# A change to a kernel

A Trainium2 kernel in raw Bass. Each change is traced through the code before it is run; then its result is given, and at the end why.

## The inputs

From the reference program:

~~~python
D_MODEL = 2048
BATCH = 1
SEQ = 512
DEPTH = 1
DEC_BATCH = 8
DEC_SEQ = 4
PAST_LEN = 2048
PAGE_SIZE = 128
D_MIX = D_MODEL
N_GROUPS = 4
D_GROUP = D_MIX // N_GROUPS
HEAD_DIM = 64
N_HEADS_FOX = D_GROUP // HEAD_DIM
N_HEADS_SB = D_GROUP // HEAD_DIM
POOL_WINDOWS = (2, 4, 8, 16)
POOL_MAX = max(POOL_WINDOWS)
POOL_CH = D_GROUP // len(POOL_WINDOWS)
CONV_W = 4
LRU_BLOCKS = 8
LRU_BLOCK_DIM = D_GROUP // LRU_BLOCKS
LRU_C = 8.0
D_FF = 4 * D_MODEL
D_IN = 9 * D_GROUP + N_HEADS_FOX
QBLOCK = 128
FORGET_BIAS = 2.0
EPS = 1e-6
kernel_name = 'hybrid_pool_rglru_fox_stickbreak_step'
~~~

The reference program's inputs, by name, type and shape:

~~~text
x_prompt: float32 [1, 512, 2048]
x_sample: float32 [8, 4, 2048]
cache_fox_kv: float32 [1, 160, 128, 2, 8, 64]
cache_fox_logf: float32 [1, 160, 128, 8]
cache_sb_kv: float32 [1, 160, 128, 2, 8, 64]
state_pool: float32 [1, 8, 15, 512]
state_conv: float32 [1, 8, 3, 512]
state_lru: float32 [1, 8, 512]
page_table: int32 [8, 16]
norm1_g: float32 [1, 2048]
w_in: float32 [1, 2048, 4616]
pool_w: float32 [1, 4, 128, 128]
pool_scale: float32 [1, 512]
conv_w: float32 [1, 4, 512]
conv_b: float32 [1, 512]
lru_wa: float32 [1, 8, 64, 64]
lru_ba: float32 [1, 512]
lru_wx: float32 [1, 8, 64, 64]
lru_bx: float32 [1, 512]
lru_lambda: float32 [1, 512]
fox_bf: float32 [1, 8]
fox_q_g: float32 [1, 64]
fox_k_g: float32 [1, 64]
out_g: float32 [1, 2048]
w_out: float32 [1, 2048, 2048]
norm2_g: float32 [1, 2048]
w_up: float32 [1, 2048, 8192]
w_down: float32 [1, 8192, 2048]
~~~

## The kernel

This version passes the check below. Parts that the changes do not touch are left out, as marked.

~~~python
from contextlib import ExitStack
import numpy as np
import concourse.bass as bass
from concourse import mybir
F32 = mybir.dt.float32
F32R = mybir.dt.float32r
I32 = mybir.dt.int32
ALU = mybir.AluOpType
ACT = mybir.ActivationFunctionType
AX_X = mybir.AxisListType.X
P = 128
D_MODEL, D_GROUP, D_FF = 2048, 512, 8192
SEQ, DEC_BATCH, DEC_SEQ = 512, 8, 4
NEW = DEC_BATCH * DEC_SEQ
TOK = SEQ + NEW
HALF = TOK // 2
EXTRA = 92
THIRD = HALF - EXTRA
SPAN = HALF + EXTRA
PAGE, PAST = 128, 2048
PAGES = PAST // PAGE
POOL_PAGES = 160
HEADS, HEAD_DIM = 8, 64
PAIRS = HEADS // 2
KEYS = PAST + NEW
KT = D_MODEL // P
GT = D_GROUP // P
ROWS = 32
POOL_MAX, CONV_W = 16, 4
LRU_C = 8.0
EPS = 1e-6
MASKED = -1.0e30
CHUNK = 2048
IN_GROUPS, OUT_GROUPS, FF_CHUNKS = 9, 4, 16
C_IN = 1
C_OUT = C_IN + 4 * IN_GROUPS
C_MLP = C_OUT + 2 * OUT_GROUPS
CHUNKS = C_MLP + 8 * FF_CHUNKS
U_POOL, X_LRU, G_LRU, FQ, FK, FV, SQ, SK, SV = range(9)
Y_POOL, Y_LRU, Y_SB, Y_FOX = U_POOL, X_LRU, SQ, FQ
V_SLOTS, X_SLOTS = 4, 6
_W = [("norm1", 16), ("norm2", 16), ("out_g", 16), ("pool_scale", 4), ("conv_w", 16), ("conv_b", 4),
      ("ba", 4), ("bx", 4), ("lam", 4), ("fox_q", 1), ("fox_k", 1), ("fox_b", 1), ("head_row", 1)]
PARAM, _at = {}, 0
for _name, _n in _W:
# ... lines 46 to 53 stand in the diff
    _at += _n
N_CONST = _at
_D = [("fox_new", DEC_BATCH * NEW), ("sb_new", DEC_BATCH * NEW), ("own_head", D_GROUP), ("spread", P),
      ("after", P), ("same_row", P), ("query", DEC_SEQ)]
DCONST, _at = {}, 0
for _name, _n in _D:
    DCONST[_name] = _at
    _at += _n
N_DCONST = _at
def build_step(nc, xT, weights, w_early, params, consts, dconsts, pool_w, lru_w, state_pool,
               state_conv, state_lru, fox_k, fox_v, sb_k, sb_v, logf_cache, page_rows, page_ids,
               y_out, kv_out, logf_out, pool_p, conv_p, lru_p, pool_s, conv_s, lru_s, part):
    ctx = ExitStack()
    BASE = 16512
    A_CONST = BASE
    A_RAW = A_CONST + 8192 + 4096 + 2176
    A_PROJ = A_RAW + 6 * CHUNK * 4
    SLOT = GT * TOK * 4
    A_ACT = A_PROJ + IN_GROUPS * SLOT
    A_END = 229344
    def at(name, shape, dt, offset):
        return nc.alloc_sbuf_tensor_at(name, shape, dt, offset=offset)
    class Region:
        def __init__(self, start, end):
            self.next, self.end = start, end
        def take(self, name, shape, dt=F32):
            size = int(np.prod(shape[1:])) * 4
            t = at(name, shape, dt, self.next)
            self.next += (size + 31) // 32 * 32
            assert self.next <= self.end, (name, self.next, self.end)
            return t
    r = Region(A_CONST, A_CONST + 8192)
    const = r.take("const", [P, N_CONST])
    par = r.take("par", [P, N_PARAM])
    logit = r.take("logit", [HEADS, TOK])
    derived = r.take("derived", [P, 24])
    idx = r.take("idx", [P, 8], I32)
    ids = r.take("ids", [1, DEC_BATCH * PAGES], I32)
    stat = r.take("stat", [P, 2, 4])
    dstat = r.take("dstat", [P, 24])
# ... lines 94 to 99 stand in the diff
    for _i in (1, 0):
        w_hi[_i] = r.take(f"w_hi{_i}", [P, CHUNK], F32R)
        w_lo[_i] = r.take(f"w_lo{_i}", [P, CHUNK], F32R)
    proj = at("proj", [P, IN_GROUPS, GT, TOK], F32, A_PROJ)
    x_act = at("x_act", [P, KT, 2 * TOK], F32R, A_ACT)
    x_in = at("x_in", [P, KT, TOK], F32, A_PROJ + 5 * SLOT)
    x_sq = at("x_sq", [P, KT, TOK], F32, A_PROJ + SLOT)
    x_rs = at("x_rs", [P, TOK], F32, A_CONST + 8192 + 4096)
    r = Region(A_PROJ + FV * SLOT, A_PROJ + (FV + 1) * SLOT)
    psum_a = r.take("psum_a", [P, POOL_MAX + SEQ])
    psum_b = r.take("psum_b", [P, POOL_MAX + SEQ])
    pseq_a = r.take("pseq_a", [P, DEC_BATCH, POOL_MAX - 1 + DEC_SEQ])
    pseq_b = r.take("pseq_b", [P, DEC_BATCH, POOL_MAX - 1 + DEC_SEQ])
    pool_w_sb = r.take("pool_w_sb", [P, GT, P])
    r = Region(A_PROJ + SQ * SLOT, A_PROJ + (SQ + 1) * SLOT)
    ext_pool = r.take("ext_pool", [P, GT, DEC_BATCH, POOL_MAX - 1 + DEC_SEQ])
    pool_d = [r.take(f"pool_d{i}", [P, TOK]) for i in range(2)]
    ext_conv = r.take("ext_conv", [P, GT, DEC_BATCH, CONV_W - 1 + DEC_SEQ])
    r = Region(A_PROJ + SK * SLOT, A_PROJ + (SK + 1) * SLOT)
    lx = r.take("lx", [P, TOK])
    lr = r.take("lr", [P, TOK])
    li = r.take("li", [P, TOK])
    la = r.take("la", [P, TOK])
    r = Region(A_PROJ + SV * SLOT, A_PROJ + (SV + 1) * SLOT)
    lm = r.take("lm", [P, TOK])
    lru_w_sb = r.take("lru_w_sb", [P, 2, GT, P])
    seq_a = r.take("seq_a", [P, DEC_BATCH, DEC_SEQ + 1])
    seq_u = r.take("seq_u", [P, DEC_BATCH, DEC_SEQ + 1])
    seq_h = r.take("seq_h", [P, DEC_BATCH, DEC_SEQ + 1])
    h0 = r.take("h0", [P, GT, DEC_BATCH])
    last_h = r.take("last_h", [P, GT])
    seq_last = r.take("seq_last", [P, GT, DEC_BATCH])
    r = Region(A_PROJ + G_LRU * SLOT, A_PROJ + (G_LRU + 1) * SLOT)
    sq_tmp = r.take("sq_tmp", [P, TOK])
    rs_tmp = r.take("rs_tmp", [P, TOK])
    y_sum = r.take("y_sum", [P, TOK])
    y_rs = r.take("y_rs", [P, TOK])
    r = Region(A_RAW, A_PROJ)
# ... lines 138 to 144 stand in the diff
    v_tok = [r.take(f"v_tok{x}", [P, GT, D_GROUP]) for x in range(2)]
    q_pad = [r.take(f"q_pad{x}", [P, DEC_BATCH, PAIRS, ROWS]) for x in range(2)]
    v_new = [r.take(f"v_new{x}", [NEW, D_GROUP]) for x in range(2)]
    k_new = [r.take(f"k_new{x}", [P, PAIRS, NEW]) for x in range(2)]
    pf = [r.take(f"pf{i}", [P, SEQ]) for i in range(2)]
    pa = [r.take(f"pa{i}", [P, SEQ]) for i in range(2)]
    r = Region(A_PROJ + G_LRU * SLOT, A_PROJ + (G_LRU + 1) * SLOT)
    wo = [r.take(f"wo{i}", [P, 2 * GT, P]) for i in range(2)]
    r = Region(A_PROJ + FV * SLOT, A_PROJ + (FV + 1) * SLOT)
    ps = [r.take(f"ps{i}", [P, SEQ]) for i in range(2)]
    ptf = r.take("ptf", [P, SEQ])
    pts = r.take("pts", [P, SEQ])
    pt_new = r.take("pt_new", [NEW, P])
    r = Region(A_PROJ + SV * SLOT, A_PROJ + (SV + 1) * SLOT)
    d_p = r.take("d_p", [P, PAGE * 4 + NEW])
    d_l = r.take("d_l", [P, PAGE * 4 + NEW])
    pt_t = r.take("pt_t", [P, 4, P])
    o_own = r.take("o_own", [P, D_GROUP])
    d_r = at("d_r", [P, PAGE * 4 + NEW], F32, A_CONST + 8192 + 4096)
    hid = at("hid", [P, 2, GT, 2 * TOK], F32R, A_PROJ)
    x_res = at("x_res", [P, KT, TOK], F32, A_PROJ + 4 * SLOT)
    r = Region(A_PROJ + 8 * SLOT, A_ACT)
    n2_tmp = [r.take(f"n2_tmp{i}", [P, TOK]) for i in range(4)]
    r = Region(A_CONST + 8192, A_RAW)
    sum_tmp = [r.take(f"sum_tmp{i}", [P, TOK]) for i in range(2)]
    bank = ctx.enter_context(nc.psum_tensor("bank", [P, 8, 512], F32))
    spare = bank[:, 6:8, 0:HALF]
    def halves(x):
        return x.rearrange("p (h t) -> p h t", h=2)
    def high_of(row):
        return halves(row[:, 0:2 * SPAN])[:, :, 0:HALF]
    def low_a(row):
        return halves(row[:, 0:2 * SPAN])[:, :, HALF:SPAN]
    def low_b(row):
        return halves(row[:, 2 * SPAN:])
    def tile_of(n):
        return 3 * (n % 2)
    def cc(name, a=0, n=1):
        return const[:, CONST[name] + a:CONST[name] + a + n]
    ident, ones, same_head = cc("ident", 0, P), cc("ones", 0, P), cc("same_head", 0, P)
# ... lines 185 to 188 left out
    minus_one = const[0:1, N_CONST - 1:N_CONST]
    def sem(name):
        return ctx.enter_context(nc.semaphore(name))
    par_in = sem("par_in")
    consts_in = sem("consts_in")
# ... lines 194 to 214 left out
    act_own = sem("act_own")
    dve_own = sem("dve_own")
    pool_own = sem("pool_own")
    stage_end = sem("stage_end")
    small_in = sem("small_in")
    ext_ready = sem("ext_ready")
    src_out = sem("src_out")
    early_outs = sem("early_outs")
    lam_ln = sem("lam_ln")
    vecs_ready = sem("vecs_ready")
    conv_ready = sem("conv_ready")
    spare_mm = sem("spare_mm")
    spare_read = sem("spare_read")
    gates_in = sem("gates_in")
    gates_sig = sem("gates_sig")
    decay_act = sem("decay_act")
    mult_sq = sem("mult_sq")
    mult_ready = sem("mult_ready")
    mult_done = sem("mult_done")
    gelu_in = sem("gelu_in")
    gelu_arg = sem("gelu_arg")
    gelu_tanh = sem("gelu_tanh")
    lru_y = sem("lru_y")
    lru_states = sem("lru_states")
    pool_diff = sem("pool_diff")
    table_in = sem("table_in")
    signs_in = sem("signs_in")
    lf_rows = sem("lf_rows")
# ... lines 243 to 248 stand in the diff
    head_norm = sem("head_norm")
    q_scaled = sem("q_scaled")
    v_turned = sem("v_turned")
    v_stored = sem("v_stored")
    q_cleared = sem("q_cleared")
    outs = sem("outs")
    kv_stored = sem("kv_stored")
    q_padded = sem("q_padded")
    decay_in = sem("decay_in")
    decay_sum = sem("decay_sum")
    decay_carry = sem("decay_carry")
    decay_copied = sem("decay_copied")
    decay_ready = sem("decay_ready")
    f_score, s_score = sem("f_score"), sem("s_score")
    f_max = sem("f_max")
    f_exp = sem("f_exp")
    f_prob, s_prob = sem("f_prob"), sem("s_prob")
    s_ln = sem("s_ln")
    s_diff = sem("s_diff")
    f_pt, s_pt = sem("f_pt"), sem("s_pt")
    f_ptsb, s_ptsb = sem("f_ptsb"), sem("s_ptsb")
    f_av, s_av = sem("f_av"), sem("s_av")
    f_y, s_y = sem("f_y"), sem("s_y")
    y_sq = sem("y_sq")
    y_mm = sem("y_mm")
    y_ln = sem("y_ln")
    y_root = sem("y_root")
    y_normed = sem("y_normed")
# ... lines 277 to 313 left out
        def wait(self, n=None):
# ... lines 315 to 324 left out
    def high_part(act, c0, i=0, step=0):
# ... lines 326 to 328 left out
        nc.scalar.activation(w_hi[c0 % 2][:], w_raw[c0 % 2][:], ACT.Copy).then_inc(w_high, 1)
    def low_part(dve, c0, i=0, step=0):
        dve.wait_ge(w_high, c0 + 1 + step * i)
        nc.vector.tensor_tensor(w_lo[c0 % 2][:], w_raw[c0 % 2][:], w_hi[c0 % 2][:].bitcast(F32),
                                ALU.subtract).then_inc(w_low, 1)
    def products(base, hi, lo, row, begin, end):
        spans = [(0, 0, SPAN), (1, SPAN, SPAN), (2, 2 * SPAN, 2 * THIRD)]
        def high():
            for b, t, n in spans:
                ins = nc.tensor.matmul(bank[:, base + b, 0:n], hi, row[:, t:t + n], start=begin, stop=end)
            return ins
        def low():
            for b, t, _ in spans[:2]:
                ins = nc.tensor.matmul(bank[:, base + b, 0:HALF], lo, row[:, t:t + HALF], start=False, stop=False)
# ... lines 343 to 350 left out
    def multiply_tile(pe, c0, n, per=0, i=0, step=0, split=None, between=None):
# ... lines 352 to 375 left out
    def multiply_down(pe, c0, n, per, slot, i=0, step=0):
# ... lines 377 to 385 left out
    def copy_extra(act, out, n, done, rows=P):
        act.wait_ge(strips, done)
        b = tile_of(n)
        nc.scalar.activation(out[:, :, 0:EXTRA], bank[0:rows, b:b + 2, HALF:SPAN], ACT.Copy)
        nc.scalar.activation(out[:, :, EXTRA:], halves(bank[0:rows, b + 2, 0:2 * THIRD]), ACT.Copy).then_inc(extra, 1)
    def sum_tile(dve, out, n, per=0, i=0, rows=P):
# ... lines 392 to 394 left out
    def low_parts(row, src, s):
        x, hi = halves(src), high_of(row).bitcast(F32)
        nc.vector.tensor_tensor(low_a(row), x[:, :, 0:EXTRA], hi[:, :, 0:EXTRA], ALU.subtract)
        nc.vector.tensor_tensor(low_b(row), x[:, :, EXTRA:], hi[:, :, EXTRA:], ALU.subtract).then_inc(s, 1)
    def gained_low(row, src, gain, s):
        x, hi = halves(src), high_of(row).bitcast(F32)
        nc.vector.scalar_tensor_tensor(out=low_a(row), in0=x[:, :, 0:EXTRA], scalar=gain, in1=hi[:, :, 0:EXTRA],
                                       op0=ALU.mult, op1=ALU.subtract)
        nc.vector.scalar_tensor_tensor(out=low_b(row), in0=x[:, :, EXTRA:], scalar=gain, in1=hi[:, :, EXTRA:],
                                       op0=ALU.mult, op1=ALU.subtract).then_inc(s, 1)
# ... lines 405 to 416 left out
    def group_norm_act(act, own, src, jobs, tmp, j0, between):
        for j, (t0, n) in enumerate(jobs):
# ... lines 419 to 425 left out
            for t in range(t0, t0 + n):
                act.wait_ge(normed, t + 1)
                nc.scalar.activation(high_of(y_row(t)), halves(tmp[t % 2][:]), ACT.Copy).then_inc(y_high, 1)
# ... lines 429 to 457 left out
    def sum_channels(pe, src, j):
        if j > 0:
            pe.wait_ge(rstd, j)
        for h in range(2):
            ins = nc.tensor.matmul(spare[:, h], ones, src[:, h * HALF:h * HALF + HALF], start=True, stop=True)
# ... lines 463 to 473 left out
    UNITS = 4 * HEADS
# ... lines 475 to 487 left out
    def _(sp):
# ... lines 489 to 504 left out
        for q in range(4):
            sp.dma_start(x_in[:, 4 * q:4 * q + 4], xT[:, 4 * q:4 * q + 4]).then_inc(x_loaded[q], 16)
            if q == 0:
                sp.dma_start(const[:], consts).then_inc(consts_in, 16)
        load_chunk(sp, 1)
        for c in range(2, C_OUT):
            load_chunk(sp, c)
            if c == 4:
# ... lines 513 to 516 left out
                sp.dma_start(ext_pool[:, :, :, 0:POOL_MAX - 1], state_pool).then_inc(small_in, 16)
# ... lines 518 to 520 left out
            if c == 12:
                sp.wait_ge(scaled, 9)
                sp.dma_start(pool_p, proj[:, U_POOL, :, SEQ - POOL_MAX + 1:SEQ]).then_inc(src_out, 16)
# ... lines 524 to 531 left out
            if c == 24:
                sp.wait_ge(new_lf, 1)
                sp.wait_ge(lf_rows, 1)
                for b in range(DEC_BATCH):
                    r0 = ROWS * (b % 4) + ROWS - HEADS
                    k0 = 4 * PAGE + DEC_SEQ * b
                    sp.dma_start(decay[r0:r0 + HEADS, b // 4, k0:k0 + DEC_SEQ],
                                 logit[:, SEQ + DEC_SEQ * b:SEQ + DEC_SEQ * b + DEC_SEQ]).then_inc(decay_in, 16)
# ... lines 540 to 546 left out
        sp.dma_start(logf_out, logit[:]).then_inc(outs, 16)
# ... lines 548 to 608 left out
    def _(pool):
        own = Own(pool, pool_own)
        pool.wait_ge(par_in, 16)
        pool.wait_ge(consts_in, 16)
        pool.dma_start(idx[:], page_rows).then_inc(lf_gather, 16)
        pool.wait_ge(lf_gather, 16)
        own.then(nc.gpsimd.tensor_scalar(idx[:], idx[:], float(HEADS), par[:, PARAM["head_row"]:PARAM["head_row"] + 1],
# ... lines 616 to 618 left out
        PRE = POOL_MAX - 1
        own.then(nc.gpsimd.memset(psum_a[:, 0:POOL_MAX], 0.0))
        own.then(nc.gpsimd.memset(psum_b[:, 0:POOL_MAX], 0.0))
# ... lines 622 to 626 left out
        for g in range(GT):
# ... lines 628 to 633 left out
            own.then(nc.gpsimd.tensor_copy(psum_a[:, POOL_MAX:], u[:, 0:SEQ]))
            own.wait()
            pool.wait_ge(ext_ready, 2)
            own.then(nc.gpsimd.tensor_copy(pseq_a[:], ext_pool[:, g]))
            a, b, sa, sb_ = psum_a, psum_b, pseq_a, pseq_b
            for level in range(g + 1):
                back = 2 ** level
                own.wait()
                own.then(nc.gpsimd.tensor_tensor(b[:, POOL_MAX:], a[:, POOL_MAX:],
                                                 a[:, POOL_MAX - back:POOL_MAX + SEQ - back], ALU.add))
                lo = 2 * back - 1
                own.then(nc.gpsimd.tensor_tensor(sb_[:, :, lo:], sa[:, :, lo:], sa[:, :, lo - back:PRE + DEC_SEQ - back],
                                                 ALU.add))
                a, b, sa, sb_ = b, a, sb_, sa
            own.wait()
            own.then(nc.gpsimd.tensor_scalar(d[:, 0:SEQ], a[:, POOL_MAX:], 1.0 / w, None, ALU.mult))
            own.then(nc.gpsimd.tensor_scalar(d[:, SEQ:].rearrange("p (b t) -> p b t", b=DEC_BATCH), sa[:, :, PRE:],
                                             1.0 / w, None, ALU.mult))
            own.wait()
            own.then(nc.gpsimd.tensor_tensor(d[:, 0:POOL_MAX], a[:, POOL_MAX:2 * POOL_MAX],
                                             cc("pool_rec", g * POOL_MAX, POOL_MAX), ALU.mult))
            own.wait()
            nc.gpsimd.tensor_tensor(d[:], d[:], u, ALU.subtract).then_inc(pool_diff, 1)
        pool.wait_ge(pool_diff, GT)
        own.then(nc.gpsimd.memset(decay[:, :, 4 * PAGE:], 0.0))
        own.wait()
        for j in range(8):
            nc.gpsimd.indirect_dma_start(decay[:, j // 4, PAGE * (j % 4):PAGE * (j % 4) + PAGE], None, logf_cache,
                                         bass.IndirectOffsetOnAxis(ap=idx[:, j:j + 1], axis=0)).then_inc(lf_gather, 16)
# ... lines 663 to 668 stand in the diff
        pool.sem_inc(q_cleared, 1)
        def load_values(u):
            b, x = divmod(u, 2)
            for c in range(4):
                n = 4 * u + c
                for j in range(4):
                    page = pool.value_load(ids[0:1, PAGES * b + 4 * j + c:PAGES * b + 4 * j + c + 1], min_val=0,
                                           max_val=POOL_PAGES - 1)
                    if j == 0 and n >= V_SLOTS:
                        pool.wait_ge(d_av, n - V_SLOTS + 1)
                    pool.dma_start(v_ring[:, n % V_SLOTS, j],
                                   (fox_v, sb_v)[x][bass.ds(page, 1)].rearrange("a p n -> (a p) n")
                                   ).then_inc(v_loaded[c], 16)
        pool.wait_ge(table_in, 16)
        for u in range(2 * DEC_BATCH):
            load_values(u)
        end_stage(pool, 2)
    @block.scalar
    def _(act):
        own = Own(act, act_own)
        def f(out, in_, func, **kw):
            return nc.scalar.activation(out, in_, func, **kw)
        act.wait_ge(par_in, 16)
        high_part(act, 0)
        for t in range(KT):
            act.wait_ge(x_loaded[t // 4], 16)
            f(high_of(x_act[:, t]), halves(x_in[:, t]), ACT.Copy, scale=pcol("norm1", t)).then_inc(a_high, 1)
        def input_squares():
# ... lines 697 to 705 left out
        def forget_log():
            lf_e = rs_tmp[0:HEADS]
            act.wait_ge(scaled, 1)
            own.then(f(lf_e, logit[:], ACT.Abs, bias=par[0:HEADS, PARAM["fox_b"]:PARAM["fox_b"] + 1]))
# ... lines 710 to 738 left out
        def pool_out(g):
            act.wait_ge(src_out, 32)
            act.wait_ge(spare_mm, SPARE["pool", g] + 1)
            f(halves(proj[:, Y_POOL, g]), spare, ACT.Copy, scale=pcol("pool_scale", g)).then_inc(spare_read, 1)
        def head_square(t):
            if t == 0:
                act.wait_ge(lru_y, GT)
                act.wait_ge(scaled, 21)
            else:
                act.wait_ge(spare_mm, SPARE["head", t - 1] + 1)
            f(sq_tmp[:], proj[:, (FQ, FK)[t // 4], t % 4], ACT.Square).then_inc(head_sq, 1)
        def head_root(t):
            act.wait_ge(spare_mm, SPARE["head", t] + 1)
            if t >= 1:
                act.wait_ge(head_norm, t)
            own.then(f(halves(rs_tmp[:]), spare, ACT.Ln, scale=1.0 / HEAD_DIM, bias=EPS))
            own.wait()
            f(rs_tmp[:], rs_tmp[:], ACT.Exp, scale=-0.5).then_inc(head_rs, 1)
        def early_root(p):
            act.wait_ge(y_mm, p + 1)
            f(halves(y_rs[:]), spare, ACT.Ln, scale=1.0 / D_GROUP, bias=EPS).then_inc(y_ln, 1)
            act.wait_ge(y_ln, p + 1)
            f(y_rs[:], y_rs[:], ACT.Exp, scale=-0.5).then_inc(y_root, 1)
        for c in range(C_OUT):
            g, step = lru_step(c)
            if c + 1 < C_OUT:
                high_part(act, c + 1)
            if c == 0:
                input_squares()
            if c == 1:
# ... lines 769 to 774 stand in the diff
                gate_sigmoids(g)
            if step == 3:
                input_scale(g)
            if step == 4:
                gelu_curve(g)
            if c in POOL_AT:
                pool_out(POOL_AT[c])
            if c >= HEAD_AT:
                head_square(c - HEAD_AT)
                if c - 1 in EARLY_AT:
                    early_root(EARLY_AT.index(c - 1))
                head_root(c - HEAD_AT)
            if c == 1 + GT * G_LRU:
                act.wait_ge(new_lf, 1)
            if c == 1 + GT * SQ:
                act.wait_ge(early_outs, 2 * 16)
                act.wait_ge(conv_ready, 2 * GT)
            if c == 1 + GT * SK:
                act.wait_ge(lru_y, GT)
            if c == 1 + GT * SV:
                act.wait_ge(early_outs, 4 * 16)
            if c == 0:
                copy_extra(act, halves(logit[:]), 0, 4, HEADS)
            else:
                copy_extra(act, halves(proj[:, (c - 1) // 4, (c - 1) % 4]), c, 4 * c + 4)
            if c == 1:
                root(act, own, x_rs[:], 0, KT)
        act.wait_ge(w_high, C_OUT)
        end_stage(act, 1)
        nc.scalar.preload_act_table_set("natural_log_exp_and_others")
        def v_store(n):
            act.wait_ge(v_turned, n + 1)
            x, tt = divmod(n, 5)
            if tt < 4:
                f(v_tok[x][:, tt], bank[:, 4 + n % 4], ACT.Copy).then_inc(v_stored, 1)
            else:
# ... lines 811 to 816 stand in the diff
            act.wait_ge(s_score, i + 1)
            a = pa[i % 2][:, 0:n]
            own.then(f(a, bank[:, 1, 0:n], ACT.Abs))
            own.wait()
            own.then(f(a, a, ACT.Exp, scale=-1.0))
            own.wait()
            f(a, a, ACT.Ln, bias=1.0).then_inc(s_ln, 1)
        def prompt_exp(i):
            n = (i % 4 + 1) * P
            act.wait_ge(f_max, i + 1)
            if i >= 2:
                act.wait_ge(f_pt, i - 1)
            f(pf[i % 2][:, 0:n], bank[:, 0, 0:n], ACT.Exp, bias=stat[:, i % 2, 0:1],
              accum_out=stat[:, i % 2, 1:2]).then_inc(f_exp, 1)
        def prompt_turned(k):
            n = (k % 4 + 1) * P
            act.wait_ge(s_pt, k + 1)
            if k >= 1:
                act.wait_ge(s_av, k)
            f(pts[:, 0:n], bank[:, 2, 0:n], ACT.Copy).then_inc(s_ptsb, 1)
        def prompt_weights(i):
            n = (i % 4 + 1) * P
            act.wait_ge(s_diff, i + 1)
            if i >= 2:
                act.wait_ge(s_pt, i - 1)
            f(ps[i % 2][:, 0:n], pa[i % 2][:, 0:n], ACT.Exp).then_inc(s_prob, 1)
        def prompt_out(k):
            h, q = divmod(k, 4)
            o = HEAD_DIM * ((h + 1) % 2)
            act.wait_ge(s_av, k + 1)
            f(proj[o:o + HEAD_DIM, Y_SB, h // 2, P * q:P * q + P], bank[o:o + HEAD_DIM, 3, P:2 * P], ACT.Copy
# ... lines 848 to 866 left out
        def seq_turned(u):
# ... lines 868 to 870 left out
            own.then(f(pt_t[:], bank[:, 5].rearrange("p (j r) -> p j r", j=4), ACT.Copy))
            f(pt_new[:], bank[0:NEW, 6, 2 * P:3 * P], ACT.Copy).then_inc(d_ptsb, 1)
# ... lines 873 to 901 left out
        for t in range(KT):
# ... lines 903 to 909 left out
            f(high_of(x_act[:, t]), halves(x_res[:, t]), ACT.Copy, scale=pcol("norm2", t)).then_inc(a_high, 1)
            square_tile(act, x_res[:, t], t, n2_tmp, K_2, 0)
        def up(c0, t0, h0_, slot, k0, i=0, step=0, first=None):
            hp = step // 2
            def high(j):
                act.wait_ge(sq_in, h0_ + j + 1 + hp * i)
                f(high_of(hid[:, slot, j]), halves(n2_tmp[j % 2][:]), ACT.Copy).then_inc(hid_h, 1)
# ... lines 917 to 947 left out
    def _(dve):
# ... lines 949 to 965 left out
        def scale_rows(c):
            out = logit[:] if c == 0 else proj[:, (c - 1) // 4, (c - 1) % 4]
            dve.wait_ge(evac, 2 + c + 1)
            v.tensor_tensor(out, out, x_rs[0:HEADS] if c == 0 else x_rs[:], ALU.mult).then_inc(scaled, 1)
        PRE = CONV_W - 1
        def channel_vectors():
            own.then(v.tensor_scalar(derived[:, 0:8], par[:, PARAM["ba"]:PARAM["ba"] + 8], -1.0, None, ALU.mult))
            own.then(v.tensor_scalar(derived[:, 20:21], pcol("fox_q"), HEAD_DIM ** -0.5, None, ALU.mult))
# ... lines 974 to 981 left out
        def forget_sum():
            low = sq_tmp[0:HEADS]
            dve.wait_ge(scaled, 1)
            own.then(v.tensor_scalar(low, logit[:], par[0:HEADS, PARAM["fox_b"]:PARAM["fox_b"] + 1], 0.0,
# ... lines 986 to 988 left out
            v.tensor_tensor(logit[:], low, rs_tmp[0:HEADS], ALU.subtract).then_inc(new_lf, 1)
        def decay_sums():
            dve.wait_ge(lf_rows, 1)
            dve.wait_ge(decay_in, 16 * 8)
            for g in range(2):
                v.tensor_tensor_scan(decay[:, g], ones[:, 0:1].to_broadcast([P, 4 * PAGE + NEW]), decay[:, g], 0.0,
# ... lines 995 to 1036 left out
        def recurrence(g):
# ... lines 1038 to 1057 left out
            def row(t):
                return t[:].rearrange("p b t -> p (b t)")
            own.then(v.tensor_tensor_scan(row(seq_h), row(seq_a), row(seq_u), 0.0, ALU.mult, ALU.add))
# ... lines 1061 to 1104 left out
        for c in range(C_OUT):
# ... lines 1106 to 1118 left out
            if step == 0:
                convolve(g)
            if step == 2:
                gate_bounds(g)
            if step == 3:
                recurrence(g)
            if step == 4:
                gated_output(g)
            if c >= HEAD_AT:
                head_scale(c - HEAD_AT)
            if c in EARLY_AT:
                early_squares(EARLY_AT.index(c))
            if c - 1 in EARLY_AT:
                early_scale(EARLY_AT.index(c - 1))
            if c == 1 + GT * SK:
                dve.wait_ge(scaled, 1 + GT * SK)
                v.tensor_scalar(proj[:, SQ], proj[:, SQ], HEAD_DIM ** -0.5, None, ALU.mult).then_inc(q_scaled, 1)
            if c == 0:
                sum_tile(dve, halves(logit[:]), 0, rows=HEADS)
            else:
                sum_tile(dve, halves(proj[:, (c - 1) // 4, (c - 1) % 4]), c)
            if c == 1:
                dve.wait_ge(consts_in, 16)
                dve.wait_ge(rstd, 1)
                scale_rows(0)
            if c >= 1:
                scale_rows(c)
        dve.wait_ge(scaled, C_OUT)
# ... lines 1147 to 1154 stand in the diff
        for x in range(2):
            for h in range(2):
                o = HEAD_DIM * h
                for a in range(PAIRS):
                    src = proj[o:o + HEAD_DIM, (FQ, SQ)[x], a, SEQ:].rearrange("p (b t) -> p b t", b=DEC_BATCH)
# ... lines 1160 to 1165 stand in the diff
            dve.wait_ge(f_score, i + 1)
            v.tensor_reduce(stat[:, i % 2, 0:1], bank[:, 0, 0:n], AX_X, ALU.max, negate=True).then_inc(f_max, 1)
        def prompt_turned(k):
            n = (k % 4 + 1) * P
            dve.wait_ge(f_pt, k + 1)
            if k >= 1:
                dve.wait_ge(f_av, k)
            v.tensor_copy(ptf[:, 0:n], bank[:, 2, 0:n]).then_inc(f_ptsb, 1)
        def prompt_out(k):
            h, q = divmod(k, 4)
            o = HEAD_DIM * (h % 2)
            dve.wait_ge(f_av, k + 1)
            v.tensor_copy(proj[o:o + HEAD_DIM, Y_FOX, h // 2, P * q:P * q + P], bank[o:o + HEAD_DIM, 3, 0:P]
                          ).then_inc(f_y, 1)
        def prompt_sums(i):
            n = (i % 4 + 1) * P
            a, z = pa[i % 2][:, 0:n], bank[:, 1, 0:n]
            dve.wait_ge(s_ln, i + 1)
            own.then(v.scalar_tensor_tensor(out=a, in0=z, scalar=0.0, in1=a, op0=ALU.max, op1=ALU.add))
            own.wait()
            own.then(v.tensor_tensor_scan(pc[:, 0:n][:, ::-1], ones[:, 0:1].to_broadcast([P, n]), a[:, ::-1], 0.0,
                                          ALU.mult, ALU.add))
            own.wait()
            v.tensor_tensor(a, z, pc[:, 0:n], ALU.subtract).then_inc(s_diff, 1)
        def prompt_prob(i):
            n = (i % 4 + 1) * P
            dve.wait_ge(f_exp, i + 1)
            own.then(v.reciprocal(stat[:, i % 2, 2:3], stat[:, i % 2, 1:2]))
# ... lines 1194 to 1207 left out
        def seq_sums(u):
# ... lines 1209 to 1213 left out
            own.then(v.tensor_tensor_scan(d_r[:, ::-1], ones[:, 0:1].to_broadcast([P, SEQ + NEW]), d_l[:, ::-1], 0.0,
# ... lines 1215 to 1217 left out
            own.then(v.tensor_tensor(d_p[:, 0:SEQ], bank[:, 4], d_r[:, 0:SEQ], ALU.subtract))
            v.tensor_tensor(d_p[:, SEQ:], bank[:, 5, 0:NEW], d_r[:, SEQ:], ALU.subtract).then_inc(d_diff, 1)
        def seq_top(u):
            dve.wait_ge(d_stat, u // 2 + 1)
            own.then(v.tensor_reduce(top[:, 0:ROWS], bank[0:1, 4, 0:P].rearrange("p (j r) -> p r j", j=4), AX_X, ALU.max))
            own.wait()
            v.tensor_copy(top[:, ROWS:].rearrange("p (j r) -> p j r", j=3),
                          top[:, 0:ROWS].rearrange("p (j r) -> p j r", j=1).to_broadcast([1, 3, ROWS])).then_inc(d_top, 1)
# ... lines 1226 to 1291 left out
        def add_to_x(t, n, per=0, i=0):
# ... lines 1293 to 1349 left out
    def _(pe):
        mm = nc.tensor.matmul
        pe.wait_ge(consts_in, 16)
        def small_product(use, w, x):
# ... lines 1354 to 1361 left out
            for h in range(2):
                ins = mm(spare[:, h], w, x[:, h * HALF:h * HALF + HALF], start=True, stop=True)
# ... lines 1364 to 1372 left out
        def head_sums(t):
            pe.wait_ge(head_sq, t + 1)
            small_product(("head", t), same_head, sq_tmp)
        for c in range(C_OUT):
# ... lines 1377 to 1384 left out
            multiply_tile(pe, c, c, split=0 if c == 0 else None, between=between)
            if c == 1:
                pe.wait_ge(x_folds, 5)
                sum_channels(pe, x_sq[:, 0], 0)
            if c == DECAY_AT + 1:
                pe.wait_ge(decay_sum, 2)
                pe.wait_ge(spare_read, SPARE["x", GT - 1] + 1)
                mm(bank[:, 7, 0:2], cc("before", 0, P), decay[:, :, 4 * PAGE - 1], start=True, stop=True
                   ).then_inc(decay_carry, 1)
            if step == 0:
                decay_gate(g)
            if c in EARLY_AT:
                pe.wait_ge(y_sq, EARLY_AT.index(c) + 1)
                pe.wait_ge(head_rs, c - HEAD_AT + 1)
                for h in range(2):
                    ins = mm(spare[:, h], ones, y_sum[:, h * HALF:h * HALF + HALF], start=True, stop=True)
                ins.then_inc(y_mm, 1)
        pe.wait_ge(strips, 4 * C_OUT)
        end_stage(pe, 1)
        def turn_values(n):
            x, tt = divmod(n, 5)
            if n >= 4:
                pe.wait_ge(v_stored, n - 3)
            rows = P if tt < 4 else NEW
            for ft in range(GT):
                ins = nc.tensor.transpose(bank[0:rows, 4 + n % 4, P * ft:P * ft + P],
                                          proj[:, (FV, SV)[x], ft, P * tt:P * tt + rows], ident)
            ins.then_inc(v_turned, 1)
# ... lines 1413 to 1418 stand in the diff
        pe.wait_ge(c_ready, 1)
        pe.wait_ge(q_padded, 18)
        pe.wait_ge(decay_ready, 2)
        def scores(i):
            h, q = divmod(i, 4)
            n = P * (q + 1)
            o = [HEAD_DIM * (h % 2), HEAD_DIM * ((h + 1) % 2)]
# ... lines 1426 to 1432 stand in the diff
                rows = slice(o[x], o[x] + HEAD_DIM)
# ... lines 1434 to 1440 stand in the diff
            if x == 1:
                pe.wait_ge(f_ptsb, k + 1)
            elif k >= 1:
                pe.wait_ge(s_ptsb, k)
            src, n = (pf, ps)[x][k % 2], k % 4 + 1
            for j in range(n):
                ins = nc.tensor.transpose(bank[:, 2, P * j:P * j + P], src[:, P * j:P * j + P], ident)
            ins.then_inc((f_pt, s_pt)[x], 1)
        def weigh(k):
            h, q = divmod(k, 4)
            heads = (h, h ^ 1)
            if k >= 1:
                pe.wait_ge(f_y, k)
                pe.wait_ge(s_y, k)
            pe.wait_ge(f_ptsb, k + 1)
            pe.wait_ge(s_ptsb, k + 1)
            for j in range(q + 1):
                for x in range(2):
                    o = HEAD_DIM * (heads[x] % 2)
                    ins = mm(bank[o:o + HEAD_DIM, 3, P * x:P * x + P],
                             v_tok[x][:, j, HEAD_DIM * heads[x]:HEAD_DIM * heads[x] + HEAD_DIM],
                             (ptf, pts)[x][:, P * j:P * j + P], start=(j == 0), stop=(j == q))
                    if j == q:
                        ins.then_inc((f_av, s_av)[x], 1)
        def seq_scores(u):
            b, x = divmod(u, 2)
            s, g = b % 4, b // 4
            if u >= 1:
# ... lines 1469 to 1473 left out
            mm(new[0:3 * ROWS], ident[:, 0:3 * ROWS], mask, start=True, stop=True)
            mm(new[3 * ROWS:], ident[:, 3 * ROWS:], mask, start=True, stop=False)
            if x == 0:
                rows = slice(ROWS * s, ROWS * s + ROWS)
                mm(new[3 * ROWS:], dc("spread", 3 * ROWS, ROWS)[rows], decay[rows, g, SEQ:], start=False, stop=False)
                mm(bank[:, 4], dc("spread", 0, P)[rows], decay[rows, g, 0:SEQ], start=True, stop=False)
            for a in range(PAIRS):
                mm(new[3 * ROWS:], q_pad[x][:, b, a], k_new[x][:, a], start=False, stop=(a == 3))
            for j in range(4):
                pe.wait_ge(k_loaded[j], 64 * (u + 1))
            for a in range(PAIRS):
                for j in range(4):
                    ins = mm(bank[ROWS * j:ROWS * j + ROWS, 4], q_pad[x][:, b, a], k_ring[:, j, :, a],
                             start=(x == 1 and a == 0), stop=(a == 3))
            ins.then_inc(d_score, 1)
        def seq_turn(u):
# ... lines 1490 to 1492 left out
            for c in range(4):
                nc.tensor.transpose(bank[:, 5, P * c:P * c + P], d_p[:, P * c:P * c + P], ident)
            nc.tensor.transpose(bank[0:NEW, 6, 2 * P:3 * P], d_p[:, SEQ:], ident).then_inc(d_pt, 1)
        def seq_shift(u):
            if u % 2 == 0:
                pe.wait_ge(d_top, u // 2 + 1)
                mm(bank[:, 4, 200:201], top[:], minus_one, start=True, stop=True).then_inc(d_shift, 1)
            else:
                pe.wait_ge(d_diff, u // 2 + 1)
                mm(bank[:, 4, 200:201], dc("after", 0, P), d_r[:, 0:1], start=True, stop=True).then_inc(d_shift, 1)
        def seq_stat(u):
            pe.wait_ge(d_max, u // 2 + 1)
            pe.wait_ge(d_prob, u + 1)
            nc.tensor.transpose(bank[0:1, 4, 0:P], dstat[:, 3:4], ident).then_inc(d_stat, 1)
        def seq_sum(u):
            pe.wait_ge(d_part, u // 2 + 1)
            mm(bank[:, 4, 202:203], dc("same_row", 0, P), dstat[:, 7:8], start=True, stop=True).then_inc(d_total, 1)
        def seq_weigh(u):
            x = u % 2
            pe.wait_ge(d_ptsb, u + 1)
            for c in range(4):
                pe.wait_ge(v_loaded[c], 64 * (u + 1))
                if c == 3:
                    mm(bank[3 * ROWS:, 6], pt_new[:, 3 * ROWS:], v_new[x][:], start=False, stop=False)
                for j in range(4):
                    ins = mm(bank[ROWS * j:ROWS * j + ROWS, 6], pt_t[:, c, ROWS * j:ROWS * j + ROWS], v_ring[:, (4 * u + c) % V_SLOTS, j],
                             start=(c == 0), stop=(c == 3))
                ins.then_inc(d_av, 1)
        def seq_combine(u):
            pe.wait_ge(d_own, u + 1)
            pe.wait_ge(d_scale, u + 1)
            for a in range(PAIRS):
                ins = mm(bank[:, 6, DEC_SEQ * a:DEC_SEQ * a + DEC_SEQ], o_own[:, P * a:P * a + P], dstat[:, 12:16],
                         start=True, stop=True)
            ins.then_inc(d_comb, 1)
        def early_product(i, part_):
# ... lines 1529 to 1533 left out
            for k in (2 * part_, 2 * part_ + 1):
                y = proj[:, EARLY[k // GT], k % GT, HALF * h:HALF * h + HALF]
                ins = mm(bank[:, 7, 0:HALF], wo[t % 2][:, k], y, start=(k == 0), stop=(k == 2 * GT - 1))
# ... lines 1537 to 1574 left out
        for j in range(KT // 2):
            multiply_pair(pe, C_OUT + j, T_OUT + 2 * j, split=0 if j == 0 else None)
        def mean_square():
            pe.wait_ge(summed, K_2 + KT)
            sum_channels(pe, n2_tmp[2], J_2)
        def up(c0, t0, i=0, step=0, split=None, between=None):
            for j in range(4):
                multiply_tile(pe, c0 + j, t0 + j, step * 40 // 16, i, step, split if j == 0 else None,
                              between if j == 0 else None)
        def down(c0, t0, h0_, slot, i=0, step=0):
            pe.wait_ge(hid_l, h0_ + 4 + step // 2 * i)
            for j in range(4):
                multiply_down(pe, c0 + j, t0 + 4 * j, step * 40 // 16, slot, i, step)
        up(C_MLP, T_MLP, split=KT, between=mean_square)
        with pe.Fori(0, FF_CHUNKS // 2 - 1) as i:
            up(C_MLP + 4, T_MLP + 4, i, 16)
            down(C_MLP + 8, T_MLP + 8, 0, 0, i, 16)
            up(C_MLP + 12, T_MLP + 24, i, 16)
            down(C_MLP + 16, T_MLP + 28, 4, 1, i, 16)
        up(CHUNKS - 12, T_LAST - 20)
        down(CHUNKS - 8, T_LAST - 16, 56, 0)
        down(CHUNKS - 4, T_LAST, 60, 1)
    ctx.close()
def constants():
    c = np.zeros((P, N_CONST), np.float32)
    def put(name, a):
        c[:, CONST[name]:CONST[name] + a.shape[1]] = a
    i, j = np.indices((P, P))
# ... lines 1603 to 1612 stand in the diff
        d[:, DCONST[name]:DCONST[name] + a.shape[1]] = a
    row, b, k = np.indices((P, DEC_BATCH, NEW))
    query = row % DEC_SEQ
    mine = (k // DEC_SEQ == b) & (row // ROWS == 3)
    put_d("fox_new", np.where(mine & (k % DEC_SEQ <= query), 0, MASKED).astype(np.float32).reshape(P, -1))
    put_d("sb_new", np.where(mine & (k % DEC_SEQ < query), 0, MASKED).astype(np.float32).reshape(P, -1))
    row, c_ = np.indices((P, D_GROUP))
    put_d("own_head", (row % ROWS // DEC_SEQ == c_ // HEAD_DIM).astype(np.float32))
    put_d("spread", (i % ROWS == j // ROWS * HEADS + j % ROWS // DEC_SEQ).astype(np.float32))
    block, head = i % ROWS // HEADS, i % HEADS
    block_, head_ = j % ROWS // HEADS, j % HEADS
    put("before", ((i // ROWS == j // ROWS) & (head == head_) & (block < block_)).astype(np.float32))
    put_d("after", ((i % ROWS == j % ROWS) & (i // ROWS > j // ROWS)).astype(np.float32))
    put_d("same_row", (i % ROWS == j % ROWS).astype(np.float32))
    row, t = np.indices((P, DEC_SEQ))
    put_d("query", (row % DEC_SEQ == t).astype(np.float32))
    return c, d
def kernel(**inputs):
    from concourse import bacc
    from concourse.bass_utils import run_bass_kernel_spmd
    a = {k: np.asarray(v) for k, v in inputs.items()}
    def feature_major(x, lead):
        x = np.moveaxis(x, -1, 0)
        return np.ascontiguousarray(np.swapaxes(x.reshape((-1, P) + x.shape[1:]), 0, 1))
    x = np.concatenate([a["x_prompt"].reshape(SEQ, D_MODEL), a["x_sample"].reshape(NEW, D_MODEL)])
    def tiles(w):
        r, c = w.shape
        return w.reshape(r // P, P, c // P, P).transpose(2, 1, 0, 3).reshape(c // P, P, -1)
# ... lines 1641 to 1643 left out
    heads = np.concatenate([w_in[:, :n_log], w_in[:, n_log + HEADS:]], axis=1)
# ... lines 1645 to 1655 left out
    pad = np.zeros((P, 1), np.float32)
    pad[:HEADS, 0] = a["fox_bf"][0]
    head_row = (np.arange(P) % HEADS).astype(np.float32)[:, None]
# ... lines 1659 to 1664 left out
    def block_diagonal(w):
        out = np.zeros((P, GT, P), np.float32)
# ... lines 1667 to 1670 left out
    def cache(c):
        c = c[0]
        k = c[:, :, 0].reshape(-1, PAGE, PAIRS, 2, HEAD_DIM).transpose(0, 3, 4, 2, 1).reshape(-1, P, PAIRS * PAGE)
# ... lines 1674 to 1678 left out
    arrays = {
# ... lines 1680 to 1687 left out
        "page_rows": np.repeat(table.reshape(2, 4, 4, 4).transpose(1, 2, 0, 3).reshape(16, 8), HEADS, axis=0),
# ... lines 1689 to 1691 left out
    shapes = {
        "y_out": (P, KT, TOK), "kv_out": (4, P, GT, TOK), "logf_out": (HEADS, TOK),
        "pool_p": (P, GT, POOL_MAX - 1), "conv_p": (P, GT, CONV_W - 1), "lru_p": (P, GT),
        "pool_s": (P, GT, DEC_BATCH, POOL_MAX - 1), "conv_s": (P, GT, DEC_BATCH, CONV_W - 1),
# ... lines 1696 to 1707 left out
    kv = [tokens_major(got["kv_out"][i]).reshape(TOK, HEADS, HEAD_DIM) for i in range(4)]
# ... lines 1709 to 1718 left out
~~~

## The check

Each version is built for the chip and then run in the instruction-level simulator with its race detector on. The run must end, and the outputs must be finite and agree with the reference within bounds. A version can fail by a data race, a semaphore race, a deadlock, NaN or inf, wrong values, a read of memory that it has not written, or a refusal by the build. The simulator fills memory that was never written with NaN and refuses most reads of bytes that still belong to an earlier tile.

## Change 1, to the kernel above

~~~diff
--- before.py
+++ after.py
@@ -46,8 +46,8 @@
     PARAM[_name] = _at
     _at += _n
 N_PARAM = _at
-_K = [("ident", P), ("ones", P), ("same_head", P), ("fox_mask", P), ("sb_mask", P),
-      ("pool_rec", GT * POOL_MAX), ("before", P), ("minus_one", 1)]
+_K = [("ident", P), ("ones", P), ("same_head", P), ("diagonal", P + 1),
+      ("two_rows", HEADS), ("pool_rec", GT * POOL_MAX), ("before", P), ("minus_one", 1)]
 CONST, _at = {}, 0
 for _name, _n in _K:
     CONST[_name] = _at
@@ -94,6 +94,9 @@
     top = r.take("top", [1, P])
     r.end += 4096
     decay = r.take("decay", [P, 2, PAGE * 4 + NEW])
+    ident_r = r.take("ident_r", [P, P], F32R)
+    diagonal_r = r.take("diagonal_r", [P, P + 1], F32R)
+    two_rows_r = r.take("two_rows_r", [P, HEADS], F32R)
     r = Region(A_RAW, A_PROJ)
     w_raw = [r.take(f"w_raw{i}", [P, CHUNK]) for i in range(2)]
     w_hi, w_lo = [None, None], [None, None]
@@ -138,7 +141,7 @@
     k_ring = r.take("k_ring", [P, 4, 4, PAIRS, PAGE])
     dconst = r.take("dconst", [P, N_DCONST])
     pc = r.take("pc", [P, SEQ])
-    c_prompt = r.take("c_prompt", [HEADS, SEQ])
+    c_prompt = r.take("c_prompt", [ROWS + HEADS, SEQ], F32R)
     xh = [r.take(f"xh{i}", [P, HALF]) for i in range(X_SLOTS)]
     r = Region(A_ACT, A_END)
     v_ring = r.take("v_ring", [P, V_SLOTS, 4, D_GROUP])
@@ -243,6 +246,10 @@
     lf_gather = sem("lf_gather")
     lf_ln = sem("lf_ln")
     new_lf = sem("new_lf")
+    const_round = sem("const_round")
+    c_cleared = sem("c_cleared")
+    c_sum = sem("c_sum")
+    c_high = sem("c_high")
     c_ready = sem("c_ready")
     head_sq = sem("head_sq")
     head_rs = sem("head_rs")
@@ -663,6 +670,7 @@
         pool.wait_ge(lf_gather, 16 * 9)
         pool.sem_inc(lf_rows, 1)
         end_stage(pool, 1)
+        nc.gpsimd.memset(c_prompt[:].bitcast(F32), 0.0).then_inc(c_cleared, 1)
         for x in range(2):
             own.then(nc.gpsimd.memset(q_pad[x][:], 0.0))
         own.wait()
@@ -769,6 +777,11 @@
                 softplus_lam()
             if c == 2:
                 forget_log()
+            if c == 4:
+                act.wait_ge(consts_in, 16)
+                f(ident_r[:], ident, ACT.Copy)
+                f(diagonal_r[:], cc("diagonal", 0, P + 1), ACT.Copy)
+                f(two_rows_r[:], cc("two_rows", 0, HEADS), ACT.Copy).then_inc(const_round, 1)
             if step == 1:
                 gate_exps(g)
             if step == 2:
@@ -811,6 +824,10 @@
                 f(v_new[x][:], bank[0:NEW, 4 + n % 4], ACT.Copy).then_inc(v_stored, 1)
         for n in range(10):
             v_store(n)
+            if n == 4:
+                act.wait_ge(c_cleared, 1)
+                act.wait_ge(c_sum, 1)
+                f(c_prompt[0:HEADS], pc[0:HEADS], ACT.Copy).then_inc(c_high, 1)
         act.wait_ge(kv_stored, 16 * 3)
         def prompt_logs(i):
             n = (i % 4 + 1) * P
@@ -1147,8 +1164,8 @@
         dve.wait_ge(lru_states, 2 * GT)
         end_stage(dve, 1)
         dve.wait_ge(new_lf, 1)
-        v.tensor_tensor_scan(c_prompt[:], ones[0:HEADS, 0:1].to_broadcast([HEADS, SEQ]), logit[:, 0:SEQ], 0.0,
-                             ALU.mult, ALU.subtract).then_inc(c_ready, 1)
+        v.tensor_tensor_scan(pc[0:HEADS], ones[0:HEADS, 0:1].to_broadcast([HEADS, SEQ]), logit[:, 0:SEQ], 0.0,
+                             ALU.mult, ALU.subtract).then_inc(c_sum, 1)
         dve.wait_ge(head_norm, 8)
         dve.wait_ge(q_scaled, 1)
         dve.wait_ge(q_cleared, 1)
@@ -1160,6 +1177,9 @@
                     r0 = 8 * a + DEC_SEQ * h
                     v.tensor_copy(q_pad[x][o:o + HEAD_DIM, :, a, r0:r0 + DEC_SEQ], src).then_inc(q_padded, 1)
             v.tensor_copy(k_new[x][:], proj[:, (FK, SK)[x], :, SEQ:]).then_inc(q_padded, 1)
+        dve.wait_ge(c_sum, 1)
+        dve.wait_ge(c_high, 1)
+        v.tensor_tensor(c_prompt[ROWS:], pc[0:HEADS], c_prompt[0:HEADS].bitcast(F32), ALU.subtract).then_inc(c_ready, 1)
         dve.wait_ge(kv_stored, 16 * 3)
         def prompt_max(i):
             n = (i % 4 + 1) * P
@@ -1413,6 +1433,7 @@
         for n in range(10):
             turn_values(n)
         pe.wait_ge(signs_in, 16)
+        pe.wait_ge(const_round, 1)
         pe.wait_ge(v_stored, 10)
         pe.wait_ge(head_norm, 8)
         pe.wait_ge(q_scaled, 1)
@@ -1426,7 +1447,8 @@
             s = [bank[:, x, 0:n] for x in range(2)]
             if i >= 1:
                 pe.wait_ge(f_exp, i)
-            mm(s[0], ident[0:HEADS, h:h + 1].to_broadcast([HEADS, P]), c_prompt[:, 0:n], start=True, stop=False)
+            mm(s[0], two_rows_r[0:ROWS + HEADS, h:h + 1].to_broadcast([ROWS + HEADS, P]), c_prompt[:, 0:n],
+               start=True, stop=False)
             if i >= 1:
                 pe.wait_ge(s_diff, i)
             for x in range(2):
@@ -1434,7 +1456,7 @@
                 mm(s[x], proj[rows, (FQ, SQ)[x], h // 2, P * q:P * q + P], proj[rows, (FK, SK)[x], h // 2, 0:n],
                    start=(x == 1), stop=False)
             for x in range(2):
-                mm(s[x][:, P * q:n], ident, cc(("fox_mask", "sb_mask")[x], 0, P), start=False, stop=True
+                mm(s[x][:, P * q:n], ident_r[:], diagonal_r[:, x:x + P], start=False, stop=True
                    ).then_inc((f_score, s_score)[x], 1)
         def turn(k, x):
             pe.wait_ge((f_prob, s_prob)[x], k + 1)
@@ -1603,10 +1625,12 @@
     put("ident", (i == j).astype(np.float32))
     put("ones", np.ones((P, P), np.float32))
     put("same_head", (i // HEAD_DIM == j // HEAD_DIM).astype(np.float32))
-    put("fox_mask", np.where(j <= i, 0, MASKED).astype(np.float32))
-    put("sb_mask", np.where(j < i, 0, MASKED).astype(np.float32))
+    row, key = np.indices((P, P + 1))
+    put("diagonal", np.where(key <= row, 0, MASKED).astype(np.float32))
     _, g, t = np.indices((P, GT, POOL_MAX))
     put("pool_rec", (1.0 / np.minimum(2 ** (g + 1), t + 1)).astype(np.float32).reshape(P, -1))
+    row, h = np.indices((P, HEADS))
+    put("two_rows", (row % ROWS == h).astype(np.float32))
     put("minus_one", np.full((P, 1), -1, np.float32))
     d = np.zeros((P, N_DCONST), np.float32)
     def put_d(name, a):
~~~

### Trace

1. The hunks, in order.
- `_K`: `fox_mask` and `sb_mask` give way to `diagonal` (129 columns) and `two_rows` (8).
- New F32R tiles `ident_r` [128,128], `diagonal_r` [128,129], `two_rows_r` [128,8] after `decay`.
- `c_prompt` goes from [8,512] F32 to [40,512] F32R.
- New semaphores `const_round`, `c_cleared`, `c_sum`, `c_high`.
- Pool: memset of `c_prompt` after stage 1.
- Act, `c == 4`: three copies into the F32R tiles, the last incrementing `const_round`.
- Act, after `v_store(4)`: copy `pc[0:8]` to `c_prompt[0:8]`.
- DVE: the scan now writes `pc[0:8]` and increments `c_sum`.
- DVE: subtract into `c_prompt[32:40]`, incrementing `c_ready`.
- PE: wait on `const_round`.
- PE: the bias matmul uses `two_rows_r` over 40 rows.
- PE: the mask matmul uses `ident_r` and `diagonal_r[:, x:x+P]`.
- Host: the two new tables.

2. Does the constant region hold the new tiles? `N_CONST` = 384 + 129 + 8 + 64 + 128 + 1 = 714, or 2856 B, rounded to 2880. `N_PARAM` = 48 + 4 + 16 + 16 + 4 = 88, or 352 B. Then `logit` 2176, `derived` 96, `idx` 32, `ids` 512, `stat` 32, `dstat` 96, `top` 512. The sum is 6688. `decay` takes 2·544·4 = 4352, reaching 11040. `ident_r` spans 11040–11552, `diagonal_r` (516, rounded to 544) ends at 12096, and `two_rows_r` ends at 12128. The limit is 8192 + 4096 = 12288, so the assert holds with 160 B spare.

3. Who else lives in those bytes? `x_rs` and `d_r` start at 12288, above them. `sum_tmp` is taken from `Region(A_CONST + 8192, A_RAW)`: 8192–10368 and 10368–12544, so `sum_tmp[1]` covers all three new tiles. It covered `decay` (old end 7168 + 4352 = 11520) as well. `decay` is read in `seq_scores`, and the new tiles are read only in the prompt `scores`. The uses of `sum_tmp` and the order of those calls are left out. No printed line writes `sum_tmp` during the attention stage.

4. Does `c_prompt` grow? Region size is `prod(shape[1:])·4` = 2048 B in both versions, so `xh` keeps its address. Only partitions 8–39 of those bytes are newly used, and no other tile of this region claims them.

5. Who held those bytes before the memset? The region is `A_RAW`, the bytes of `w_raw`, `w_hi` and `w_lo`. The memset stands after `end_stage(pool, 1)`. PE reaches its `end_stage` after `pe.wait_ge(strips, 4 * C_OUT)`, Act after `act.wait_ge(w_high, C_OUT)`. The body of `end_stage` is left out. The scan into `pc`, in the same region, follows `end_stage(dve, 1)` and `new_lf`, at the place where the old scan wrote this region. Pool's neighbour instructions write `q_pad`, a different tile in `A_ACT`.

6. The order of writes to `c_prompt`. The memset increments `c_cleared` on the instruction itself. Act waits `c_cleared >= 1` and `c_sum >= 1`, copies, and increments `c_high`. DVE waits `c_sum`, which covers its own read of `pc` after its own scan, and then `c_high`. That orders its write of rows 32–39 after Act's copy and, through Act's wait, after the memset. PE waits `c_ready >= 1` before `scores`. Rows 8–31 hold the zeros of the memset, so all 40 rows read by the matmul are written.

7. Is `pc` overwritten early? `prompt_sums` scans into `pc[:, 0:n]` on DVE after `s_ln >= i + 1`. `s_ln` follows `s_score`, which PE increments after waiting `c_ready`, and `c_ready` follows both readers of `pc[0:8]`. The write-after-read is ordered by that chain.

8. Can the new waits close a cycle? Act at n = 4 needs `c_cleared` (Pool, right after stage 1) and `c_sum` (DVE, after stage 1 and `new_lf`). Neither depends on `v_stored`. `v_store(4)` needs `v_turned >= 5`, and `turn_values(4)` needs `v_stored >= 1`, already given. DVE waits for `c_high` after the `q_pad` copies, which need `q_cleared`, `head_norm` and `q_scaled`, none from Act's second stage. PE's `const_round` comes from stage 1. Each new semaphore gets one increment and is waited at 1, so no wait is ambiguous.

9. The three Act copies at `c == 4`. They read `const` after `consts_in >= 16` and write three disjoint tiles. Only the third increments `const_round`. The Trainium skill, "PSUM — Partial Sum Buffer", states that the ScalarE queue is strict FIFO and that an update attached to an engine instruction fires on its completion. Besides that, many later Act instructions with their own increments (`extra`, `v_stored >= 10`) lie before the first PE read. The stage-1 tenants near these bytes are `decay` (ends at 11040) and `x_rs` (starts at 12288), both clear of them.

10. Is the subtract legal? Both inputs, `pc[0:8]` and `c_prompt[0:8]`, start at partition 0. The Trainium skill, "VectorE: DVE Perf Modes", says the back end compares the start partitions of the SBUF inputs and refuses when they differ; here they agree, and the two-quadrant hang condition is not met. The output starts at partition 32, a quadrant start, with 8 partitions. The same page models inputs and outputs with separate start quadrants, a differing output only holding the instruction.

11. The bias values. `two_rows[row, h]` = 1 where `row % 32 == h`, so within rows 0–39 column h has ones at h and 32 + h. For h = 0: rows 0, 32; h = 3: rows 3, 35; h = 7: rows 7, 39. The product is high[h] + low[h] = `pc[h]`, the old bias. Both operands start at partition 0 with K = 40, M = 128, and n = 128, 256, 384, 512, within one bank. `start=True` still opens bank 0.

12. The masks. For x = 0, column j is `key = j`, open where j <= row: the old `fox_mask`. For x = 1, `key = j + 1`, open where j + 1 <= row, that is j < row: the old `sb_mask`. Columns 1–128 lie within 129. 0 and 1 are exact after rounding, and a rounded −1e30 still masks; the sum stays finite. Flags and increments are unchanged.

13. The F32R operand forms. The bias matmul has a stationary operand with free step 0, a form the old line used in F32, now in F32R with 40 rows. The mask operand for x = 1 starts 4 bytes into its tile, which meets the element-size alignment rule for a 4-byte type; its count, 128, is even. Its producers are Act and DVE writes typed F32R, like `high_part` and `low_part`, except rows 8–31, written as F32 zeros through `bitcast(F32)`. On further limits for F32R operands, or on a memset through a bitcast as their producer, the Trainium skill does not say. This remains a build risk that the printed lines neither prove nor close.

14. Weighing. Space fits by 160 B, every new read has a writer, the waits form no cycle, and the values match the old ones. No printed line shows a certain fault. The open risks are a refusal over the F32R operand forms (step 13) and the unseen uses of `sum_tmp` (step 3). The riskiest new access is PE's read of all 40 rows of `c_prompt`, written by three engines; it is closed by `pe.wait_ge(c_ready, 1)` at the end of the chain `c_cleared`, `c_high`, `c_ready`. The version is expected to pass.

Verdict before the run: it passes the check (chance of passing: 66 in 100).

### Result

The version failed with a data race.

~~~text
PsumBankConflict: PSUM bank conflict (core 0): PE WRITE(bank) and the earlier PE WRITE(bank) both use PSUM bank 0, partitions 0-31, and nothing orders them: the earlier instruction is PE instruction #3252 and engine PE is only synchronized with PE instructions through #3221. PSUM collision: two Tensor Engine matmuls from different row tiles (stationary operands at SBUF partitions 0 and 64, tiling mode 64x128) write the same PSUM bank quadrant (partitions 0-127 and 0-127) without ordering. The PE array runs different row tiles of one tiling mode concurrently; on trn2 this is NRT error 1004 (PSUM_COLLISION) at 4 or more fp32 columns per matmul and silently wrong sums at 1-2 columns.
Prior Instruction I-15836 :  PE Matmult wait:S[f_exp]>=4 out=[dt.float32@bank_set:[[4096, 128], [1, 128]]] in=[dt.float32r@c_prompt_101_set:[[512, 40], [1, 128]], dt.float32r@two_rows_r_61_set+1:[[8, 40], [0, 128]]] start_tensor_calc=True stop_tensor_calc=False tile_size=(64, 128) tile_position=(0, 0) 
Current Instruction I-15838 :  PE Matmult wait:S[s_diff]>=4 out=[dt.float32@bank_set:[[4096, 128], [1, 128]]] in=[dt.float32@proj_68_set+1262080:[[19584, 64], [1, 128]], dt.float32@proj_68_set+1259904:[[19584, 64], [1, 128]]] start_tensor_calc=False stop_tensor_calc=False tile_size=(64, 128) tile_position=(64, 0) 
~~~

## Trying a fix

The message names two PE writes to bank 0. The earlier is the bias matmul, which reads `two_rows_r` and `c_prompt` over 40 rows, tile (64, 128) at (0, 0). The later is a score matmul with `proj` rows 64 to 127, tile (64, 128) at (64, 0). After `f_exp` >= 4 this is i = 4, head 1, where `o[0]` is 64. Queue order does not keep two row tiles of one mode apart. The old bias had 8 rows, a smaller tile than 64; `ROWS + HEADS` in the new operands sets off the fault at odd heads. A repair must keep high and low rows while leaving the 64-row mode. Reading all 128 rows does so, given zeros below row 40; splitting high and low at rows 0 and 32 would make two row tiles again.

~~~diff
--- before.py
+++ after.py
@@ -142,5 +142,5 @@
     dconst = r.take("dconst", [P, N_DCONST])
     pc = r.take("pc", [P, SEQ])
-    c_prompt = r.take("c_prompt", [ROWS + HEADS, SEQ], F32R)
+    c_prompt = r.take("c_prompt", [P, SEQ], F32R)
     xh = [r.take(f"xh{i}", [P, HALF]) for i in range(X_SLOTS)]
     r = Region(A_ACT, A_END)
@@ -1180,5 +1180,6 @@
         dve.wait_ge(c_sum, 1)
         dve.wait_ge(c_high, 1)
-        v.tensor_tensor(c_prompt[ROWS:], pc[0:HEADS], c_prompt[0:HEADS].bitcast(F32), ALU.subtract).then_inc(c_ready, 1)
+        v.tensor_tensor(c_prompt[ROWS:ROWS + HEADS], pc[0:HEADS], c_prompt[0:HEADS].bitcast(F32),
+                        ALU.subtract).then_inc(c_ready, 1)
         dve.wait_ge(kv_stored, 16 * 3)
         def prompt_max(i):
@@ -1448,5 +1449,5 @@
             if i >= 1:
                 pe.wait_ge(f_exp, i)
-            mm(s[0], two_rows_r[0:ROWS + HEADS, h:h + 1].to_broadcast([ROWS + HEADS, P]), c_prompt[:, 0:n],
+            mm(s[0], two_rows_r[:, h:h + 1].to_broadcast([P, P]), c_prompt[:, 0:n],
                start=True, stop=False)
             if i >= 1:
~~~

The bias matmul now spans the full array, as the mask matmul on the same bank does, so it shares no 64-row mode with the scores. The memset covers all 128 rows; rows 64 and up of `two_rows_r` have ones, but they meet zeros. The region size counts only the free dimension, so no address moves, and the semaphore chain is unchanged. The remaining risk is a fault past i = 4 that the first one hid, such as an overlap with `sum_tmp`. Chance of passing: 88 in 100.

The patched version passed the check.

The run confirms that taking the bias matmul out of the 64-row mode removes the conflict; the patched version was not run on a chip. The patch cures the fault and adds no wait. It gives up nothing of the change, though the memset and bias read now cover 128 rows. "A repair must keep high and low rows while leaving the 64-row mode" is too strong: a wait on the bias matmul's completion would also order the pair. That 8 rows took "a smaller tile than 64" is inferred, not printed.

## Why change 1 failed

The rule is in the Trainium skill, "PSUM — Partial Sum Buffer": different row tiles of one tiling mode may not write one bank × quadrant unsynchronised. On a chip, error 1004 would follow when the two overlap, since each writes more than 4 fp32 columns (not run). Before the change the bias matmul had 8 rows, likely a smaller tiling mode than the 64-row scores, and that kept the two out of one mode.

The trace in hindsight. Step 11 stood on the faulty line: "Both operands start at partition 0 with K = 40, M = 128 ... within one bank." It checked values and bank size, and did not ask what orders consecutive matmuls into bank 0. It never looked at the neighbour on PE, though `scores` prints both `mm(s[x], proj[rows, ...` and `o = [HEAD_DIM * (h % 2), ...]`. The growth from 8 to 40 rows, past 32, should have raised the tiling question, and one odd head worked by hand would have answered it.

Step 14's "No printed line shows a certain fault" is false. Its list of open risks leaves this one out, and the riskiest new access was not PE's read of `c_prompt` but the 40-row matmul's write of bank 0. The sums of steps 2 and 3 recount correctly. The risks of steps 3 and 13 (`sum_tmp` overlap, F32R forms) did not come true: the build accepted the patched version's F32R forms, and its run reported no overlap.

To carry over. When a change alters the row count of a matmul, work out its row tile and compare it with the neighbouring matmuls into the same PSUM bank, for odd as well as even heads. For two row tiles of one tiling mode writing one bank × quadrant, queue order is not enough: order them with a wait, or, as the patch does, take one of them out of that mode.
